# A change to a kernel

A Trainium2 kernel in raw Bass. Each change is traced through the code before it is run; then its result is given, and at the end why.

## The inputs

From the reference program:

~~~python
D_MODEL = 1024
BATCH = 1
SEQ = 512
DEPTH = 2
N_MIXERS = 2
N_POOL_LAYERS = (DEPTH + 1) // 2
N_MLA_LAYERS = DEPTH // 2
POOL_WINDOWS = (2, 4, 8, 16)
N_POOL_GROUPS = len(POOL_WINDOWS)
POOL_GROUP = D_MODEL // N_POOL_GROUPS
N_HEADS = D_MODEL // 128
QK_NOPE_DIM = 128
QK_ROPE_DIM = 64
V_HEAD_DIM = 128
Q_LORA_RANK = 3 * D_MODEL // 8
KV_LORA_RANK = D_MODEL // 8
QK_HEAD_DIM = QK_NOPE_DIM + QK_ROPE_DIM
ROPE_THETA = 10000.0
Q_BLOCK = 128
D_FF = ((8 * D_MODEL // 3 + 255) // 256) * 256
RMS_EPS = 1e-6
DEPTH_2 = 1
N_MIXERS_2 = 4
QBLOCK = 128
NORM_EPS = 1e-6
NEG_BIG = -1e30
F32 = jnp.float32
DA_HEADS = 8
DA_HEAD_DIM = 64
DA_IN_WIDTH = 3 * DA_HEADS * 2 * DA_HEAD_DIM
NSA_HEADS = 16
NSA_KV_GROUPS = 2
NSA_HEAD_DIM = 64
NSA_QBLOCK = 64
CMP_BLOCK = 32
CMP_STRIDE = 16
CMP_HIDDEN = 256
SEL_BLOCK = 64
N_SELECT = 8
WINDOW = 512
NSA_IN_WIDTH = NSA_HEADS * NSA_HEAD_DIM + 6 * NSA_KV_GROUPS * NSA_HEAD_DIM + 3 * NSA_HEADS
GDN_HEADS = 8
GDN_HEAD_DIM = 128
def setup_inputs(seed=0):
    out = dict(first_inputs(seed))
    for name, value in second_inputs(seed + 1).items():
        if name != "x":
            out[name + "_2"] = value
    return out
def setup_inputs(seed=0):
    import zlib
    import numpy as np
    out = dict(_drawn_inputs(seed))
    spreads = {}
    factors = {'mla_q_norm': 8.0,
     'mla_kv_norm': 6.359,
     'norm_ffn_2': 3.616,
     'da_q_norm_2': 3.797,
     'da_k_norm_2': 3.41,
     'da_subln_2': 3.66,
     'moe_b_group_2': 4.746,
     'moe_b_router_2': 7.007}
    for name, (base, spread) in spreads.items():
        noise = np.random.default_rng([zlib.crc32(name.encode()), seed]).standard_normal(out[name].shape)
        drawn = base * np.exp(spread * noise) if base else spread * noise
        out[name] = jnp.asarray(drawn.astype(out[name].dtype))
    for name, factor in factors.items():
        out[name] = (out[name] * factor).astype(out[name].dtype)
    return out
~~~

## The kernel

This version passes the check below. Parts that the changes do not touch are left out, as marked.

~~~python
from contextlib import ExitStack
from dataclasses import dataclass
import numpy as np
import concourse.bass as bass
from concourse import mybir
F32 = mybir.dt.float32
F32R = mybir.dt.float32r
I32 = mybir.dt.int32
U32 = mybir.dt.uint32
ALU = mybir.AluOpType
ACT = mybir.ActivationFunctionType
AX_X = mybir.AxisListType.X
P = 128
S = 512
T = S // P
D = 1024
C = D // P
# ... lines 18 to 20 left out
UNIT = 2048
SLOTS = 2
POOL_WINDOWS = (2, 4, 8, 16)
H = 8
# ... lines 25 to 27 left out
MLA_SCALE = 192.0 ** -0.5
ROPE_THETA = 10000.0
NEG = -1e30
# ... lines 31 to 38 left out
ROUNDS = S // P
U_POOL = 0
U_FFN0 = 1
FFN_UNITS = 3 * FC // 2
U_MLA = U_FFN0 + FFN_UNITS
U_MLA_OUT = U_MLA + 7
U_FFN1 = U_MLA + 11
U_DA = U_FFN1 + FFN_UNITS
U_DA_OUT = U_DA + 12
# ... lines 48 to 54 stand in the diff
    _at += _width
CONST_WIDTH = _at
BAND_WIDTH = 4 * (P + P + 16)
GAIN_COLS = {}
_at = 0
for _name, _width in (("mix0", C), ("ffn0", C), ("mix1", C), ("ffn1", C), ("mix2", C), ("moe", C),
                      ("q_lora", 3), ("kv_lora", 1), ("da_q", 1), ("da_k", 1), ("da_sub", 1)):
    GAIN_COLS[_name] = (_at, _width)
    _at += _width
GAIN_WIDTH = _at
@dataclass
class NormSems:
# ... lines 67 to 72 left out
    turned: object
# ... lines 74 to 79 left out
def down_unit(n):
    return 6 * n + 6 if n < E - 1 else 6 * n + 4
def constants():
    p = np.arange(P)
    out = np.zeros((P, CONST_WIDTH), np.float32)
    def put(name, value):
# ... lines 86 to 93 stand in the diff
    put("iota", np.broadcast_to(p[None, :], (P, P)))
    inv = np.float32(1.0) / np.float32(ROPE_THETA) ** (np.arange(0, ROPE, 2, dtype=np.float32) / np.float32(ROPE))
    put("inv_freq", inv[None, :])
    put("token1", p[:, None] + P * (np.arange(2 * T)[None, :] % T) + 1)
    put("priority", (G - np.arange(G))[None, :])
    put("turns", P * np.arange(ROUNDS + 1)[None, :])
    put("nobody", S + 1 + p[:, None])
    band = np.zeros((P, BAND_WIDTH), np.float32)
    for g, win in enumerate(POOL_WINDOWS):
        t, s = p[:, None], p[None, :]
        inside = (s - win < t) & (t <= s)
        first = np.where(inside, 1.0 / np.minimum(s + 1, win), 0.0) - (s == t)
        rest = np.where(inside, 1.0 / win, 0.0) - (s == t)
        s = np.arange(16)[None, :]
# ... lines 108 to 112 left out
def build_program(nc, stream, experts, x, positions, gains, rows, lams, router, consts, band, out, moe_rows):
    ctx = ExitStack()
    with ctx:
        def sb(name, shape, dt=F32, where=None):
            return (where or ctx).enter_context(nc.sbuf_tensor(name, shape, dt))
# ... lines 118 to 120 left out
        def sem(name):
            stage_sems.append(nc.alloc_semaphore(name))
            return stage_sems[-1]
        def recycle():
            nc.clear_and_free_semaphores(list(stage_sems))
            stage_sems.clear()
            nc.all_engine_barrier()
        PS = ctx.enter_context(nc.psum_tensor("PS", [P, 8, 512], F32))
# ... lines 129 to 136 stand in the diff
        AH = sb("AH", [P, C, S], F32R)
        AL = sb("AL", [P, C, S], F32R)
        wctx = ctx.enter_context(ExitStack())
        raw = sb("raw", [P, SLOTS, UNIT], where=wctx)
        WH = sb("WH", [P, SLOTS, UNIT], F32R, where=wctx)
        WL = sb("WL", [P, SLOTS, UNIT], F32R, where=wctx)
        def const(name):
            a, w = CONST_COLS[name]
            return cst[:, a:a + w]
# ... lines 146 to 148 left out
        ident = const("ident")
# ... lines 150 to 155 left out
        def load_unit(sp, u, turn=0):
# ... lines 157 to 159 left out
            src = stream[u, :, :] if isinstance(turn, int) else stream[bass.ds(v, 1), :, :].rearrange("a p n -> p (a n)")
            sp.dma_start(raw[:, u % SLOTS, :], src).then_inc(unit_landed[u % SLOTS], 16)
        def split_hi(act, u, turn=0):
            act.wait_ge(unit_landed[u % SLOTS], 16 * (u // SLOTS + 1) + 16 * turn)
            if u >= SLOTS:
                act.wait_ge(unit_used, u - SLOTS + 1 + SLOTS * turn)
            act.activation(WH[:, u % SLOTS, :], raw[:, u % SLOTS, :], ACT.Copy).then_inc(unit_hi, 1)
        def split_lo(dve, u, turn=0):
            dve.wait_ge(unit_hi, u + 1 + SLOTS * turn)
            dve.tensor_tensor(WL[:, u % SLOTS, :], raw[:, u % SLOTS, :], WH[:, u % SLOTS, :].bitcast(F32),
                              ALU.subtract).then_inc(unit_lo, 1)
# ... lines 171 to 174 left out
        def invert_root(block, tag, before_act, before_dve):
            meaned = sem(tag + "meaned")
            rooted = sem(tag + "rooted")
            inverted = sem(tag + "inverted")
            @block.scalar
            def _(act):
                before_act(act)
                act.wait_ge(meaned, 1)
                act.activation(rstd[:, 4:8], rstd[:, 0:4], ACT.Sqrt).then_inc(rooted, 1)
            @block.vector
            def _(dve):
                before_dve(dve)
                dve.tensor_scalar(rstd[:, 0:4], rstd[:, 0:4], 1.0 / D, EPS, ALU.mult, ALU.add).then_inc(meaned, 1)
                dve.wait_ge(rooted, 1)
                dve.reciprocal(rstd[:, 0:4], rstd[:, 4:8]).then_inc(inverted, 1)
                dve.wait_ge(inverted, 1)
        def normalize(block, tag, xs, gain_name=None, split=(), junk=None, tile_here=None,
# ... lines 192 to 197 left out
            turned = sem(tag + "turned")
            hi = sem(tag + "hi")
            lo = sem(tag + "lo")
            def squares_act(act):
                if junk is not None:
                    for n, t in enumerate(act_tiles):
# ... lines 204 to 206 left out
                        act.activation(junk[:, n % 2, :], X[:, t, :], ACT.Square,
                                       accum_out=rstd[:, t:t + 1]).then_inc(squared_a, 1)
# ... lines 209 to 219 left out
            def _(act):
                if meanwhile:
                    meanwhile[0](act)
                for u in split:
                    split_hi(act, u)
                if gain_name:
                    for c in range(C):
                        act.wait_ge(turned, c + 1)
                        act.activation(out_hi[:, c, :], PS[:, c, :], ACT.Copy,
                                       scale=gain_col(gain_name, c)).then_inc(hi, 1)
# ... lines 230 to 243 left out
            def _(pe):
                if gain_name:
                    for t in range(T):
                        pe.wait_ge(scaled, t + 1)
                        for c in range(C):
                            mm = pe.transpose(PS[:, c, t * P:(t + 1) * P], xs[:, t, c * P:(c + 1) * P], ident)
                            if t == T - 1:
                                mm.then_inc(turned, 1)
            return scaled, turned, lo
        def square_tile(act, b, n, t, junk=None):
            act.wait_ge(b.added, n + 1)
            if junk is None:
                junk = PS[:, 2 * t:2 * t + 2, :].rearrange("p a n -> p (a n)")
# ... lines 257 to 291 left out
        def pool_and_first_swiglu():
# ... lines 293 to 298 left out
            copied = sem("constants_copied")
# ... lines 300 to 306 left out
            mixed = sem("pool_mixed")
            b = norm_sems("n0")
            f = norm_sems("n1")
            with ExitStack() as tmp, nc.Block() as block:
# ... lines 311 to 321 left out
                def _(sp):
                    for t in range(T):
                        sp.dma_start(X[:, t, :], x[t * P:(t + 1) * P, :]).then_inc(tile_here[t], 16)
                    sp.dma_start(bands[:, :], band[:, :]).then_inc(tables_here, 16)
                    load_unit(sp, 0)
                    sp.dma_start(scale_row[:, :], rows[0:1, :].broadcast_to([P, D])).then_inc(row_here, 16)
                    load_unit(sp, 1)
                    sp.dma_start(cst[:, :], consts[:, :]).then_inc(consts_here, 16)
                    sp.dma_start(ffn_row[:, :], rows[3:4, :].broadcast_to([P, D])).then_inc(ffn_row_here, 16)
                    load_unit(sp, 2)
                    sp.dma_start(final_row[:, :], rows[1:2, :].broadcast_to([P, D])).then_inc(final_row_here, 16)
                @block.scalar
                def _(act):
                    act.dma_start(gain[:, :], gains[:, :]).then_inc(gains_here, 16)
                    act.wait_ge(gains_here, 16)
                    act.activation(spare[:, 0:1], gain[:, 0:1], ACT.Square).then_inc(copied, 1)
                    act.wait_ge(copied, 1)
                    act.activation(spare[:, 1:2], spare[:, 0:1], ACT.Sqrt).then_inc(copied, 1)
# ... lines 340 to 344 left out
                    def pooled_hi(t):
                        act.wait_ge(pooled, t + 1)
                        act.activation(AH[:, :, t * P:(t + 1) * P], tile_banks(t), ACT.Copy).then_inc(p_hi, 1)
                    pooled_hi(0)
                    act.wait_ge(w_scaled, 1)
                    for c in range(C):
                        w = slice(c * 256, (c + 1) * 256)
                        act.activation(WH[:, 0, w], raw[:, 0, w], ACT.Copy,
                                       scale=gain_col("mix0", c)).then_inc(unit_hi if c == C - 1 else w_hi, 1)
# ... lines 354 to 370 left out
                def _(dve):
# ... lines 372 to 383 left out
                    dve.tensor_tensor(w4, w4, scale_row[:, :].rearrange("p (g d) -> p g d", g=4).unsqueeze(2)
                                      .broadcast_to([P, 4, 2, 256]), ALU.mult).then_inc(w_scaled, 1)
# ... lines 386 to 398 left out
                    def add(t):
                        if t < T - 1:
                            dve.wait_ge(mixed, t + 1)
# ... lines 402 to 416 left out
                    tile_lo(dve, f, 1, 1)
                    add(3)
                    mean_tile(dve, f, 3, 3)
                    gain_tile(dve, f, 3, 3, rows_g, ffn_row)
                    split_lo(dve, 2)
# ... lines 422 to 429 stand in the diff
                    dve.tensor_scalar(gain[:, a:a + 1], gain[:, a:a + 1], 1.0 - LAMBDA_INIT, None,
                                      ALU.mult).then_inc(copied, 1)
                @block.tensor
                def _(pe):
                    pe.wait_ge(warmed, 1)
# ... lines 435 to 437 left out
                    for t in range(T):
                        pe.wait_ge(scaled, t + 1)
                        for c in range(C):
                            g = c // 2
                            acc = PS[:, 2 * t + c // 4, (c % 4) * P:(c % 4 + 1) * P]
# ... lines 443 to 450 left out
                    for t in range(T):
# ... lines 452 to 459 left out
                        mm.then_inc(mixed if t < T - 1 else unit_used, 1)
# ... lines 461 to 465 left out
        def square_sums(act, added, summed, junk, tiles):
            for n, t in enumerate(tiles):
# ... lines 468 to 470 left out
                act.activation(junk[:, n % 2, :], X[:, t, :], ACT.Square,
                               accum_out=rstd[:, t:t + 1]).then_inc(summed, 1)
# ... lines 473 to 499 left out
        def swiglu(block, tag, u0, silu, FH, FL, entered, meanwhile):
# ... lines 501 to 511 left out
            def _(act):
                act.sem_inc(gate_free, 2)
            @block.vector
            def _(dve):
                dve.sem_inc(up_free, 2)
                dve.sem_inc(h_lo, 1)
            @block.sync
            def _(sp):
                with nc.sync.Fori(0, n) as i:
                    for k in range(2):
                        load_unit(sp, u0 + 2 + k, i)
                for u in range(u0 + 2 * n + 2, u0 + FFN_UNITS + 2):
                    load_unit(sp, u)
            @block.tensor
            def _(pe):
                def pair(part, k, tokens):
# ... lines 528 to 533 left out
                for half in range(2):
                    tokens = slice(half * 256, half * 256 + 256)
                    pe.wait_ge(entered.lo, 2 * half + 2)
# ... lines 537 to 601 left out
        def mla_down(CTH, CTL, KR, rot, xs):
# ... lines 603 to 624 left out
            with ExitStack() as tmp, nc.Block() as block:
# ... lines 626 to 637 left out
                def _(sp):
                    sp.dma_start(pos[:, :], positions[:, :]).then_inc(rope_in, 16)
                    for u in range(U_MLA + 2, U_MLA + 5):
                        load_unit(sp, u)
                @block.tensor
                def _(pe):
# ... lines 644 to 674 left out
                    for t in range(T):
                        pe.wait_ge(scaled, 2 * (t + 1))
                        for c in range(4):
                            mm = pe.transpose(PS[:, 4 + c, t * P:(t + 1) * P], dn[:, t, c * P:(c + 1) * P], ident)
                            if t == T - 1:
                                mm.then_inc(turned, 1)
# ... lines 681 to 684 left out
                    mm.then_inc(turned, 1)
                @block.scalar
                def _(act):
# ... lines 688 to 690 left out
                    for t in range(T):
                        act.wait_ge(main_made, t + 1)
                        act.activation(dn[:, t, 0:Q_LORA], PS[:, t, 0:Q_LORA], ACT.Square,
                                       accum_out=sc[:, t:t + 1]).then_inc(squared, 1)
                        act.activation(dn[:, t, Q_LORA:512], PS[:, t, Q_LORA:512], ACT.Square,
                                       accum_out=sc[:, 4 + t:5 + t]).then_inc(squared, 1)
                    act.wait_ge(meaned, 2)
                    act.activation(sc[:, 8:16], sc[:, 0:8], ACT.Sqrt).then_inc(rooted, 1)
                    act.wait_ge(unit_used, U_MLA + 3)
                    act.activation(krt[0:ROPE, :], PS[0:ROPE, 4, :], ACT.Copy).then_inc(rope_made, 1)
                    act.wait_ge(rope_made, 2)
                    act.activation(kr[:, :, :, :].rearrange("p t a n -> p (t a n)"), PS[:, 5, 0:T * ROPE],
                                   ACT.Copy).then_inc(kr_copied, 1)
                    split_hi(act, U_MLA + 3)
                    for c in range(4):
                        act.wait_ge(turned, c + 1)
                        act.activation(CTH[:, c, :], PS[:, 4 + c, :], ACT.Copy,
                                       scale=gain_col("q_lora", c)).then_inc(hi, 1)
                    act.wait_ge(turned, 5)
                    act.activation(KR[:, :], PS[:, 0, :], ACT.Copy).then_inc(kr_out, 1)
                @block.vector
                def _(dve):
# ... lines 713 to 735 left out
                    dve.tensor_scalar(ang[:, 1, :, :], ang[:, 1, :, :], 0.5 * np.pi, None, ALU.add).then_inc(angle, 1)
# ... lines 737 to 740 left out
                    dve.wait_ge(squared, 2 * T)
# ... lines 742 to 744 left out
                    dve.reciprocal(sc[:, 0:8], sc[:, 8:16]).then_inc(inverted, 1)
                    dve.wait_ge(inverted, 1)
# ... lines 747 to 767 left out
        def mla_up(CTH, CTL, rot, QN, QR, KN, V):
            made = sem("mla_up_made")
            emptied = [sem("mla_up_emptied_act"), sem("mla_up_emptied_dve")]
            rotated = sem("mla_q_rotated")
            n_plain = 4 + 8 + 8 + 8
            with ExitStack() as tmp, nc.Block() as block:
                qr = sb("mla_qr", [P, T, 512], where=tmp)
                qrot = sb("mla_qrot", [P, T, H, 2, 32], where=tmp)
                qrm = sb("mla_qrm", [P, 2, 2, 512], where=tmp)
                def home(n):
# ... lines 778 to 789 stand in the diff
                        load_unit(sp, u)
                @block.tensor
                def _(pe):
                    for n in range(n_plain + 4):
                        if n >= 8:
                            pe.wait_ge(emptied[n % 2], (n - 8) // 2 + 1)
                        acc = PS[:, n % 8, :]
                        u = U_MLA + (3 if n < 4 else 4 if n < 8 else 5 if n < 12 else 6)
# ... lines 798 to 800 left out
                        if n < 4:
                            for c in range(3):
                                w = slice(c * 512, (c + 1) * 512)
# ... lines 804 to 817 left out
                        else:
                            for t in range(T):
                                pe.wait_ge(rotated, 4 * (t + 1))
                                src = qrot[:, t, 2 * (n - 28):2 * (n - 28) + 2, :, :]
# ... lines 822 to 828 left out
                def _(act):
                    split_hi(act, U_MLA + 4)
                    for n in range(0, n_plain + 4, 2):
                        act.wait_ge(made, n + 1)
                        dst, scale = home(n)
                        act.activation(dst, PS[:, n % 8, :], ACT.Copy, scale=scale).then_inc(emptied[0], 1)
                        if n in (4, 8, 12):
                            split_hi(act, U_MLA + 5 + (n - 4) // 4)
                @block.vector
                def _(dve):
                    split_lo(dve, U_MLA + 4)
                    for n in range(1, n_plain + 4, 2):
                        dve.wait_ge(made, n + 1)
                        dst, scale = home(n)
                        dve.tensor_scalar(dst, PS[:, n % 8, :], scale, None, ALU.mult).then_inc(emptied[1], 1)
                        if n in (5, 9, 13):
                            split_lo(dve, U_MLA + 5 + (n - 5) // 4)
                        if n in (5, 7, 9, 11):
                            t = (n - 5) // 2
                            dve.wait_ge(emptied[0], t // 2 + 1)
                            dve.wait_ge(emptied[1], t // 2 + 1)
                            if t >= 2:
                                dve.wait_ge(rotated, 4 * (t - 1))
                            for w in range(2):
                                dve.tensor_tensor(qrm[:, t % 2, w, :].rearrange("p (a n) -> p a n", n=32),
                                                  qr[:, t, :].rearrange("p (a n) -> p a n", n=32),
                                                  rot[:, w, t:t + 1, :].broadcast_to([P, 2 * H, 32]),
                                                  ALU.mult).then_inc(rotated, 1)
                            dve.wait_ge(rotated, 4 * t + 2)
                            by_sin, by_cos = (qrm[:, t % 2, w, :].rearrange("p (h a n) -> p h a n", a=2, n=32)
                                              for w in range(2))
                            dve.tensor_tensor(qrot[:, t, :, 0, :], by_cos[:, :, 0, :], by_sin[:, :, 1, :],
# ... lines 861 to 990 stand in the diff
            o_hi = sem("mo_hi")
            o_lo = sem("mo_lo")
            made = sem("mo_made")
            row_here = sem("ffn1_row_here")
            root_loaded = sem("mo_root_loaded")
            f = norm_sems("n3")
            with nc.Block() as block:
                def unit_into(pe, d, t):
                    u = u0 + d
                    for j in (2 * d, 2 * d + 1):
                        for half in range(2):
                            w = slice((j % 2) * D + half * 512, (j % 2) * D + half * 512 + 512)
                            mm = product(pe, PS[:, 2 * t + half, :], AH[:, j, t * P:(t + 1) * P],
# ... lines 1004 to 1007 left out
                def _(pe):
                    for t in range(T):
                        for c in range(C):
                            mm = pe.transpose(PS[:, c, t * P:(t + 1) * P], O[:, t, c * P:(c + 1) * P], ident)
                            if t == T - 1:
                                mm.then_inc(turned, 1)
# ... lines 1014 to 1022 left out
                def _(act):
                    for c in range(C):
                        act.wait_ge(turned, c + 1)
                        act.activation(AH[:, c, :], PS[:, c, :], ACT.Copy).then_inc(o_hi, 1)
                    for d in range(2, 4):
                        split_hi(act, u0 + d)
                @block.vector
                def _(dve):
                    for c in range(C):
                        dve.wait_ge(o_hi, c + 1)
                        dve.tensor_tensor(AL[:, c, :], PS[:, c, :], AH[:, c, :].bitcast(F32), ALU.subtract).then_inc(o_lo, 1)
                    for d in range(2, 4):
                        split_lo(dve, u0 + d)
                held.close()
                with ExitStack() as tmp:
# ... lines 1038 to 1044 left out
                    def _(sp):
                        sp.dma_start(ffn_row[:, :], rows[4:5, :].broadcast_to([P, D])).then_inc(row_here, 16)
                        for u in range(u0 + 2, U_FFN1 + 2):
                            load_unit(sp, u)
                    @block.tensor
                    def _(pe):
                        pe.wait_ge(unit_lo, u0 + 4)
                        for t in range(T):
                            mm = unit_into(pe, 2, t)
                            if t == T - 1:
                                mm.then_inc(unit_used, 1)
                            mm = unit_into(pe, 3, t)
                            mm.then_inc(made if t < T - 1 else unit_used, 1)
                            if t in (1, 2):
                                turn_tile(pe, f, t - 1, t - 1, rows_g)
                    @block.scalar
                    def _(act):
                        act.activation(spare[:, 3:4], ident[:, 0:1], ACT.Sqrt).then_inc(root_loaded, 1)
# ... lines 1063 to 1112 left out
            def _(dve):
                dve.wait_ge(final_row_here, 16)
                for t in range(T):
                    dve.scalar_tensor_tensor(X[:, t, :], X[:, t, :], rstd[:, t:t + 1], final_row[:, :], ALU.mult,
                                             ALU.mult).then_inc(gained, 1)
# ... lines 1118 to 1170 left out
            def _(sp):
                sp.dma_start(lam[:, :, :].rearrange("p a n -> p (a n)"),
                             lams.broadcast_to([P, 256])).then_inc(lam_here, 16)
                for u in range(U_DA + 2, U_DA + 6):
                    load_unit(sp, u)
                sp.wait_ge(gained, T)
                sp.dma_start(final_row[:, :], rows[2:3, :].broadcast_to([P, D])).then_inc(moe_gain_here, 16)
                for u in range(U_DA + 6, U_END):
                    load_unit(sp, u)
# ... lines 1180 to 1283 left out
                dve.tensor_scalar(unsloped[:, :], const("unslope"), gain_col("da_q"), None,
                                  ALU.mult).then_inc(lam_ready, 1)
# ... lines 1286 to 1325 left out
                def turn(j):
                    q = j % T
                    if j == 0:
                        pe.wait_ge(qk_here[0], 8)
                        pe.wait_ge(qk_here[1], 8)
                    pe.wait_ge(combined, j + 1)
                    if j >= 2:
                        pe.wait_ge(copied, j - 1)
                    for k in range(q + 1):
                        mm = pe.transpose(PS[:, 4 + j % 2, k * P:(k + 1) * P], buffer(j, 0)[:, k * P:(k + 1) * P], ident)
                    mm.then_inc(turned, 1)
                def weigh(j):
                    h, q = divmod(j, T)
                    pe.wait_ge(copied, j + 1)
                    if q == 0 and h >= 2:
                        pe.wait_ge(heads_out, h - 1)
                    for k in range(q + 1):
                        mm = pe.matmul(PS[:, 6 + h % 2, q * P:(q + 1) * P], turned_probs[:, j % 2, k * P:(k + 1) * P],
                                       V[:, k, h * P:(h + 1) * P], start=(k == 0), stop=(k == q))
                    mm.then_inc(weighed, 1)
# ... lines 1346 to 1468 left out
            def _(act):
                act.activation(spare[:, 3:4], ident[:, 0:1], ACT.Sqrt).then_inc(rooted, 1)
                act.wait_ge(step, 5)
                act.activation(stat[:, 1, :, :], stat[:, 0, :, :], ACT.Sqrt).then_inc(rooted, 1)
                for t in range(T):
                    act.wait_ge(b.turned, t + 1)
                    act.activation(AH[:, :, t * P:(t + 1) * P], tile_banks(t), ACT.Copy,
                                   scale=gain_col("da_sub")).then_inc(b.hi, 1)
                for d in range(2, 4):
                    split_hi(act, u0 + d)
                square_sums(act, added, sem("do_next_summed"), O, range(T))
# ... lines 1480 to 1571 left out
            def _(sp):
                sp.dma_start(wr[:, :, :].rearrange("p c n -> p (c n)"), router[0:P, :]).then_inc(here, 16)
                sp.dma_start(bias[:, :], router[P:P + 1, 0:20].broadcast_to([P, 20])).then_inc(here, 16)
                prefetch(sp, 0, 4)
                for t in range(T):
                    sp.wait_ge(gained, t + 1)
                    sp.dma_start(moe_rows[t * P:(t + 1) * P, :], rows_g[:, t, :]).then_inc(rows_stored, 16)
                sp.dma_start(moe_rows[S:S + P, :], rows_g[:, 0, :]).then_inc(rows_stored, 16)
                sp.dma_start(out[0:S, :].rearrange("(t p) d -> p t d", p=P), X[:, :, :]).then_inc(x_stored, 16)
                sp.dma_start(out[S:S + P, :], X[:, 0, :]).then_inc(x_stored, 16)
                prefetch(sp, 4, ERAW)
# ... lines 1583 to 1656 left out
                dve.tensor_scalar(both_r[:, T, :], const("iota")[:, 0:E], 0.0, None, ALU.mult).then_inc(selected, 1)
# ... lines 1658 to 1716 left out
                    ins = dve.tensor_scalar(onehot[:, k, :], const("iota"), slot[:, k:k + 1], None, ALU.is_equal)
# ... lines 1718 to 1731 left out
        def run_experts():
# ... lines 1733 to 1753 left out
            with ExitStack() as tmp, nc.Block() as block:
# ... lines 1755 to 1776 left out
                def _(sp):
                    sp.wait_ge(counted, 1)
                    final = sp.value_load(counts[0:1, 1:2], min_val=EUNITS // ERAW - 1,
                                          max_val=ROUNDS * EUNITS // ERAW - 1)
                    with nc.sync.Fori(0, final) as i:
                        following = (i + 1) % (EUNITS // ERAW)
                        for j in range(ERAW):
                            sp.wait_ge(unit_lo, ERAW * i + j + 1)
                            sp.dma_start(eraw[:, j, :],
                                         experts[bass.ds(following, 1), j, :, :].rearrange("a p n -> p (a n)")
                                         ).then_inc(landed[j], 16)
# ... lines 1788 to 1847 left out
                def _(act):
# ... lines 1849 to 1851 left out
                    with nc.scalar.Fori(0, rounds) as r:
# ... lines 1853 to 1868 left out
                        def y_out(n):
                            act.wait_ge(unit_used, EUNITS * r + down_unit(n) + 2 + ESLOTS)
                            act.wait_ge(y_free, E * r + n + 1)
                            act.activation(y[:, n % 2, :], PS[:, 5:7, :].rearrange("p a n -> p (a n)"), ACT.Copy,
                                           scale=share[:, n:n + 1]).then_inc(y_made, 1)
# ... lines 1874 to 1994 left out
        with ExitStack() as held:
            QN = sb("QN", [P, H, S], where=held)
            KN = sb("KN", [P, H, S], where=held)
            QR = sb("QR", [P, H // 2, S], where=held)
            KR = sb("KR", [P, S], where=held)
            V = sb("V", [P, T, D], where=held)
            with ExitStack() as tmp:
                CTH = sb("CTH", [P, 4, S], F32R, tmp)
                CTL = sb("CTL", [P, 4, S], F32R, tmp)
                rot = sb("rot", [P, 2, T, 32], where=tmp)
# ... lines 2005 to 2018 stand in the diff
        recycle()
        wctx.close()
        run_experts()
def lay_out(a):
    units = np.zeros((U_END, P, UNIT), np.float32)
    def chunks(w):
        return w.reshape(w.shape[0] // P, P, w.shape[1]).transpose(1, 0, 2)
    units[U_POOL] = a["pool_w"][0].reshape(4, 2, P, 256).transpose(2, 0, 1, 3).reshape(P, UNIT)
    for layer, u0 in ((0, U_FFN0), (1, U_FFN1)):
        for part, w in ((0, a["ffn_w_gate"][layer]), (1, a["ffn_w_up"][layer])):
            v = chunks(w).reshape(P, C, FC // 2, 256)
            units[u0 + part:u0 + FC:2] = v.transpose(2, 0, 1, 3).reshape(FC // 2, P, UNIT)
# ... lines 2031 to 2033 left out
    units[U_MLA] = w[:, 0:4, 0:512].reshape(P, UNIT)
# ... lines 2035 to 2086 left out
~~~

## The check

Each version is built for the chip and then run in the instruction-level simulator with its race detector on. The run must end, and the outputs must be finite and agree with the reference within bounds. A version can fail by a data race, a semaphore race, a deadlock, NaN or inf, wrong values, a read of memory that it has not written, or a refusal by the build. The simulator fills memory that was never written with NaN and refuses most reads of bytes that still belong to an earlier tile.

## Change 1, to the kernel above

~~~diff
--- before.py
+++ after.py
@@ -48,7 +48,7 @@
 U_END = U_DA + 16
 CONST_COLS = {}
 _at = 0
-for _name, _width in (("ident", P), ("causal", P), ("alibi", S), ("before", P), ("iota", P), ("unslope", H),
+for _name, _width in (("ident", P), ("causal", S), ("alibi", S), ("before", P), ("iota", P), ("unslope", H),
                       ("inv_freq", ROPE // 2), ("token1", 2 * T), ("priority", G), ("turns", ROUNDS + 1),
                        ("nobody", 1)):
     CONST_COLS[_name] = (_at, _width)
@@ -86,8 +86,8 @@
         a, w = CONST_COLS[name]
         out[:, a:a + w] = value
     put("ident", np.eye(P))
-    put("causal", np.where(p[None, :] <= p[:, None], 0.0, NEG))
     dist = p[:, None] + (S - P) - np.arange(S)[None, :]
+    put("causal", np.where(dist >= 0, 0.0, -NEG))
     put("alibi", np.where(dist >= 0, dist, -NEG))
     put("unslope", -(2.0 ** (8.0 * np.arange(1, H + 1) / H))[None, :])
     put("before", p[:, None] < p[None, :])
@@ -129,8 +129,6 @@
         X = sb("X", [P, T, D])
         cst = sb("cst", [P, CONST_WIDTH])
         gain = sb("gain", [P, GAIN_WIDTH])
-        identr = sb("identr", [P, P], F32R)
-        causalr = sb("causalr", [P, P], F32R)
         rstd = sb("rstd", [P, 8])
         spare = sb("spare", [P, 8])
         final_row = sb("final_row", [P, D])
@@ -422,8 +420,6 @@
                     tile_lo(dve, f, 2, 2)
                     tile_lo(dve, f, 3, 3)
                     dve.wait_ge(consts_here, 16)
-                    dve.tensor_copy(identr[:, :], ident).then_inc(copied, 1)
-                    dve.tensor_copy(causalr[:, :], const("causal")).then_inc(copied, 1)
                     a = GAIN_COLS["da_q"][0]
                     dve.tensor_scalar(gain[:, a:a + 1], gain[:, a:a + 1], 0.125, None, ALU.mult).then_inc(copied, 1)
                     a = GAIN_COLS["da_sub"][0]
@@ -778,12 +774,12 @@
                     if n < 4:
                         return qr[:, n, :], 1.0
                     if n < 12:
-                        return QN[:, n - 4, :], MLA_SCALE
+                        return QN[:, n - 4, :], -MLA_SCALE
                     if n < 20:
                         return KN[:, n - 12, :], 1.0
                     if n < 28:
                         return V[:, (n - 20) // 2, (n % 2) * 512:(n % 2 + 1) * 512], 1.0
-                    return QR[:, n - 28, :], MLA_SCALE
+                    return QR[:, n - 28, :], -MLA_SCALE
                 @block.sync
                 def _(sp):
                     for u in range(U_MLA + 5, U_MLA + 9):
@@ -861,130 +857,120 @@
                                               ALU.subtract).then_inc(rotated, 1)
                             dve.tensor_tensor(qrot[:, t, :, 1, :], by_cos[:, :, 1, :], by_sin[:, :, 0, :],
                                               ALU.add).then_inc(rotated, 1)
-        def attend(tag, maps, scores, V, O, units, prepare=None, head_squares=None):
-            scored = sem(tag + "scored")
-            maxed = sem(tag + "maxed")
-            exped = sem(tag + "exped")
-            factored = sem(tag + "factored")
-            combined = sem(tag + "combined")
-            turned = sem(tag + "turned")
-            copied = sem(tag + "copied")
-            weighed = sem(tag + "weighed")
-            emptied = sem(tag + "emptied")
-            ready = sem(tag + "ready")
-            squared = sem(tag + "squared")
-            N = H * T
-            ahead = 4 // maps
+        def mla_attend(QN, KN, QR, KR, V, O):
+            scored = sem("m_scored")
+            maxed = sem("m_maxed")
+            exped = sem("m_exped")
+            exp_loaded = sem("m_exp_loaded")
+            inverted = sem("m_inverted")
+            turned = sem("m_turned")
+            copied = sem("m_copied")
+            weighed = sem("m_weighed")
+            emptied = sem("m_emptied")
+            N = H // 2 * T
+            RING = 3
             with ExitStack() as tmp, nc.Block() as block:
-                probs = sb(tag + "probs", [P, 2, maps, S], where=tmp)
-                mixed = sb(tag + "mixed", [P, 2, S], where=tmp) if maps == 2 else None
-                turned_probs = sb(tag + "turned_probs", [P, 2, S], where=tmp)
-                neg_max = sb(tag + "neg_max", [P, N * maps], where=tmp)
-                total = sb(tag + "total", [P, N * maps], where=tmp)
-                factor = sb(tag + "factor", [P, N * maps], where=tmp)
-                junk = sb(tag + "junk", [P, 4, P], where=tmp) if head_squares is not None else None
-                neg_lambda, extra = prepare(tmp, block, ready) if prepare else (None, 0)
+                probs = sb("m_probs", [P, RING, 2, S], where=tmp)
+                turned_probs = sb("m_turned_probs", [P, 2, 2, S], where=tmp)
+                least = sb("m_least", [P, N, 2], where=tmp)
+                total = sb("m_total", [P, N, 2], where=tmp)
+                factor = sb("m_factor", [P, N, 2], where=tmp)
                 @block.tensor
                 def _(pe):
+                    def scores(i):
+                        pair, q = divmod(i, T)
+                        mine = slice(q * P, (q + 1) * P)
+                        keys = slice(0, (q + 1) * P)
+                        if i >= 2:
+                            pe.wait_ge(maxed, 2 * (i - 1))
+                        for m in range(2):
+                            half = slice(64 * m, 64 * m + 64)
+                            pe.matmul(PS[:, 2 * (i % 2) + m, keys], QR[half, pair, mine], KR[half, keys], start=True,
+                                      stop=False)
+                        for m in range(2):
+                            h = 2 * pair + m
+                            pe.matmul(PS[:, 2 * (i % 2) + m, keys], QN[:, h, mine], KN[:, h, keys], start=False,
+                                      stop=True).then_inc(scored, 1)
+                    def turn(j):
+                        for m in range(2):
+                            pe.wait_ge(exped, 2 * j + m + 1)
+                            if j >= 1:
+                                pe.wait_ge(copied, 2 * (j - 1) + m + 1)
+                            for k in range(j % T + 1):
+                                mm = pe.transpose(PS[:, 4 + m, k * P:(k + 1) * P],
+                                                  probs[:, j % RING, m, k * P:(k + 1) * P], ident)
+                            mm.then_inc(turned, 1)
+                    def weigh(j):
+                        pair, q = divmod(j, T)
+                        if q == 0 and pair:
+                            pe.wait_ge(emptied, T * (pair - 1) + 1)
+                        for m in range(2):
+                            h = 2 * pair + m
+                            pe.wait_ge(copied, 2 * j + m + 1)
+                            if j >= T:
+                                pe.wait_ge(emptied, j - T + 1)
+                            for k in range(q + 1):
+                                mm = pe.matmul(PS[:, 6 + m, q * P:(q + 1) * P],
+                                               turned_probs[:, j % 2, m, k * P:(k + 1) * P],
+                                               V[:, k, h * P:(h + 1) * P], start=(k == 0), stop=(k == q))
+                        mm.then_inc(weighed, 1)
+                    scores(0)
                     for i in range(N + 3):
+                        if i + 1 < N:
+                            scores(i + 1)
+                        if 0 <= i - 2 < N:
+                            turn(i - 2)
+                        if 0 <= i - 3 < N:
+                            weigh(i - 3)
+                @block.scalar
+                def _(act):
+                    act.activation(spare[:, 4:5], ident[:, 0:1], ACT.Exp).then_inc(exp_loaded, 1)
+                    for i in range(N + 2):
                         if i < N:
-                            h, q = divmod(i, T)
-                            if i >= ahead:
-                                pe.wait_ge(exped, maps * (i - ahead + 1))
-                            if i == 0 and extra:
-                                pe.wait_ge(ready, extra)
-                            for m in range(maps):
-                                scores(pe, h, q, m, PS[:, maps * (i % ahead) + m, 0:(q + 1) * P]).then_inc(scored, 1)
+                            w = (i % T + 1) * P
+                            for m in range(2):
+                                act.wait_ge(maxed, 2 * i + m + 1)
+                                act.activation(probs[:, i % RING, m, 0:w], probs[:, i % RING, m, 0:w], ACT.Exp,
+                                               bias=least[:, i, m:m + 1], scale=-1.0,
+                                               accum_out=total[:, i, m:m + 1]).then_inc(exped, 1)
                         j = i - 2
                         if 0 <= j < N:
-                            q = j % T
-                            pe.wait_ge(combined if maps == 2 else exped, j + 1)
+                            w = (j % T + 1) * P
                             if j >= 2:
-                                pe.wait_ge(copied, j - 1)
-                            src = mixed[:, j % 2, :] if maps == 2 else probs[:, j % 2, 0, :]
-                            for k in range(q + 1):
-                                mm = pe.transpose(PS[:, 4 + j % 2, k * P:(k + 1) * P], src[:, k * P:(k + 1) * P], ident)
-                            mm.then_inc(turned, 1)
-                        j = i - 3
-                        if 0 <= j < N:
-                            h, q = divmod(j, T)
-                            pe.wait_ge(copied, j + 1)
-                            if j >= 2:
-                                pe.wait_ge(emptied, j - 1)
-                            for k in range(q + 1):
-                                mm = pe.matmul(PS[:, 6 + j % 2, 0:P], turned_probs[:, j % 2, k * P:(k + 1) * P],
-                                               V[:, k, h * P:(h + 1) * P], start=(k == 0), stop=(k == q))
-                            mm.then_inc(weighed, 1)
-                @block.scalar
-                def _(act):
+                                act.wait_ge(weighed, j - 1)
+                            for m in range(2):
+                                act.wait_ge(turned, 2 * j + m + 1)
+                                act.activation(turned_probs[:, j % 2, m, 0:w], PS[:, 4 + m, 0:w],
+                                               ACT.Copy).then_inc(copied, 1)
+                        if i == 5:
+                            split_hi(act, U_MLA + 8)
+                @block.vector
+                def _(dve):
                     for i in range(N + 4):
                         if i < N:
                             w = (i % T + 1) * P
-                            for m in range(maps):
-                                n = maps * i + m
-                                act.wait_ge(maxed, n + 1)
-                                if i >= 2:
-                                    act.wait_ge(combined if maps == 2 else turned, i - 1)
-                                act.activation(probs[:, i % 2, m, 0:w], PS[:, maps * (i % ahead) + m, 0:w], ACT.Exp,
-                                               bias=neg_max[:, n:n + 1],
-                                               accum_out=total[:, n:n + 1]).then_inc(exped, 1)
-                        j = i - 2
-                        if 0 <= j < N:
-                            w = (j % T + 1) * P
-                            act.wait_ge(turned, j + 1)
-                            if j >= 2:
-                                act.wait_ge(weighed, j - 1)
-                            act.activation(turned_probs[:, j % 2, 0:w], PS[:, 4 + j % 2, 0:w],
-                                           ACT.Copy).then_inc(copied, 1)
-                        j = i - 4
-                        if 0 <= j < N and head_squares is not None:
-                            h, q = divmod(j, T)
-                            act.wait_ge(emptied, j + 1)
-                            if j >= 4:
-                                act.wait_ge(squared, j - 3)
-                            act.activation(junk[:, j % 4, :], O[:, q, h * P:(h + 1) * P], ACT.Square,
-                                           accum_out=head_squares[:, q, h:h + 1]).then_inc(squared, 1)
-                        if i == 1:
-                            for u in units:
-                                split_hi(act, u)
-                @block.vector
-                def _(dve):
-                    for i in range(N + 3):
-                        if i < N:
-                            w = (i % T + 1) * P
-                            for m in range(maps):
-                                n = maps * i + m
-                                dve.wait_ge(scored, n + 1)
-                                dve.tensor_reduce(neg_max[:, n:n + 1], PS[:, maps * (i % ahead) + m, 0:w], AX_X,
-                                                  ALU.max, negate=True).then_inc(maxed, 1)
+                            if i >= RING:
+                                dve.wait_ge(turned, 2 * (i - RING) + 2)
+                            for m in range(2):
+                                dve.wait_ge(scored, 2 * i + m + 1)
+                                dve.tensor_tensor_reduce(probs[:, i % RING, m, 0:w], PS[:, 2 * (i % 2) + m, 0:w],
+                                                         const("causal")[:, S - w:S], 1.0, -NEG * 1e8, ALU.add, ALU.min,
+                                                         least[:, i, m:m + 1]).then_inc(maxed, 1)
                         j = i - 1
                         if 0 <= j < N:
-                            n = maps * j
-                            w = (j % T + 1) * P
-                            dve.wait_ge(exped, maps * (j + 1))
-                            dve.reciprocal(factor[:, n:n + maps], total[:, n:n + maps]).then_inc(factored, 1)
-                            if maps == 2:
-                                dve.wait_ge(factored, 2 * j + 1)
-                                dve.scalar_tensor_tensor(factor[:, n + 1:n + 2], total[:, n:n + 1], neg_lambda,
-                                                         factor[:, n + 1:n + 2], ALU.mult,
-                                                         ALU.mult).then_inc(factored, 1)
-                                dve.wait_ge(factored, 2 * j + 2)
-                                if j >= 2:
-                                    dve.wait_ge(turned, j - 1)
-                                dve.scalar_tensor_tensor(mixed[:, j % 2, 0:w], probs[:, j % 2, 1, 0:w],
-                                                         factor[:, n + 1:n + 2], probs[:, j % 2, 0, 0:w], ALU.mult,
-                                                         ALU.add).then_inc(combined, 1)
-                        j = i - 3
+                            dve.wait_ge(exped, 2 * j + 2)
+                            dve.reciprocal(factor[:, j, :], total[:, j, :]).then_inc(inverted, 1)
+                        j = i - 4
                         if 0 <= j < N:
-                            h, q = divmod(j, T)
-                            n = maps * j
+                            pair, q = divmod(j, T)
                             dve.wait_ge(weighed, j + 1)
-                            dve.wait_ge(factored, maps * (j + 1))
-                            dve.tensor_scalar(O[:, q, h * P:(h + 1) * P], PS[:, 6 + j % 2, 0:P], factor[:, n:n + 1],
-                                              None, ALU.mult).then_inc(emptied, 1)
-                        if i == 1:
-                            for u in units:
-                                split_lo(dve, u)
+                            dve.wait_ge(inverted, j + 1)
+                            dve.tensor_tensor(O[:, q, 2 * pair * P:2 * (pair + 1) * P].rearrange("p (m d) -> p m d", m=2),
+                                              PS[:, 6:8, q * P:(q + 1) * P],
+                                              factor[:, j, :].unsqueeze(2).broadcast_to([P, 2, P]),
+                                              ALU.mult).then_inc(emptied, 1)
+                        if i == 7:
+                            split_lo(dve, U_MLA + 8)
         def mla_out_and_second_swiglu(O, held):
             u0 = U_MLA_OUT
             turned = sem("mo_turned")
@@ -2005,14 +1991,7 @@
                 mla_down(CTH, CTL, KR, rot, QN[:, :, :].rearrange("p (t a) s -> p t (a s)", t=T))
                 mla_up(CTH, CTL, rot, QN, QR, KN, V)
             O = sb("mla_O", [P, T, D], where=held)
-            def mla_scores(pe, h, q, m, acc):
-                keys = slice(0, (q + 1) * P)
-                mine = slice(q * P, (q + 1) * P)
-                half = slice((h % 2) * 64, (h % 2) * 64 + 64)
-                pe.matmul(acc, QN[:, h, mine], KN[:, h, keys], start=True, stop=False)
-                pe.matmul(acc, QR[half, h // 2, mine], KR[half, keys], start=False, stop=False)
-                return pe.matmul(acc[:, q * P:(q + 1) * P], identr[:, :], causalr[:, :], start=False, stop=True)
-            attend("m", 1, mla_scores, V, O, (U_MLA + 8,))
+            mla_attend(QN, KN, QR, KR, V, O)
             recycle()
             mla_out_and_second_swiglu(O, held)
         differential_attention()
~~~

### Trace

1. Hunks in order.
- `CONST_COLS`: "causal" widens from 128 to 512 columns, and `cst` grows 1536 bytes a partition.
- `constants`: "causal" is 0 where `dist >= 0`, otherwise +1e30.
- `identr`, `causalr` removed.
- Their two `tensor_copy` lines are removed, with two increments of `copied`.
- `home`: QN and QR are scaled by `-MLA_SCALE`.
- `attend` becomes `mla_attend`: 16 trips of two heads. Scores use banks 0 to 3, transposes banks 4 and 5, outputs banks 6 and 7. `probs` is a ring of 3, `turned_probs` a ring of 2.
- The call site drops `mla_scores`.

2. Removed copies. They carried no wait, and `dve.wait_ge(consts_here, 16)` stays. The printed wait `act.wait_ge(copied, 1)` follows ScalarE's own first increment. The VectorE increments come long after. Other waits on this `copied` and other uses of `identr` would be in lines left out. The printed later stages use `ident`.

3. Mask and values. The slice is `const("causal")[:, S - w:S]`, with w = 128(q+1). Local column c is s = 512 − w + c, so dist = p + 384 − s = p + 128q − c. For q=0 the key is kept when c ≤ p. For q=3 it is kept when c ≤ p + 384. That is the causal rule. Scores are negated, and masked entries become about 1e30. The minimum starts from 1e38, which is finite in fp32 (limit 3.4e38), and equals −max. Exp gets `scale=-1.0, bias=least`, giving exp(s − max), and masked entries give exp(−1e30) = 0. The diagonal contributes 1, so `total` ≥ 1 and the reciprocal is finite.

4. Operands. `tensor_tensor_reduce` has one PSUM tensor input and one SBUF input, and writes to SBUF. The Trainium skill, "PSUM — Partial Sum Buffer", allows VectorE one PSUM tensor input. The final `tensor_tensor` has [128,2,128] on all three operands, one of them in PSUM. The signature of `tensor_tensor_reduce` is not printed, so the argument order is read from the call. New SBUF: `probs` 12 KiB, `turned_probs` 8 KiB, against 4 + 4 KiB before. The total cannot be formed, because allocations are left out.

5. Score matmuls. For even i, m=0 writes bank 0 from partitions 0 to 63 and m=1 writes bank 1 from partitions 64 to 127. These are two row tiles in different banks, each with its own `start=True`. The QN matmul then accumulates into bank `2*(i%2)+m`. The start on bank 1 leaves the bits of bank 0 alone. Head 2·pair+m matches `QR[half, pair]`, as in `h % 2`, `h // 2` before.

6. Score banks. Can scores(i) overwrite what VectorE still reads? The wait is `pe.wait_ge(maxed, 2 * (i - 1))`. For i=2 it is 2, both reduces of trip 0 in banks 0 and 1. For i=9 it is 16, trip 7. For i=15 it is 28, trip 13. VectorE reads after `scored ≥ 2i+m+1`. At m=0 only bank `2*(i%2)` is read while TensorE writes the neighbouring bank.

7. `probs` ring. VectorE writes slot i%3, and ScalarE rewrites it in place after `maxed ≥ 2i+m+1`. TensorE reads it after `exped ≥ 2j+m+1`. For i=3, `turned ≥ 2` means both transposes of j=0 are complete, and they waited on the Exp. For i=15, `turned ≥ 26` covers j=12, slot 0. `least`, `total` and `factor` have a column per trip, and each read follows `maxed`, `exped` or `inverted`.

8. Banks 4 and 5 and `turned_probs`. turn(j), part m, waits for `copied ≥ 2(j-1)+m+1`, the previous copy out of that bank. For j=1, m=1 that value is 2. The copy waits for `turned ≥ 2j+m+1` and `weighed ≥ j-1`. For j=2 that is weigh(0), the last reader of slot 0. Widths agree at w, so no unwritten column is read.

9. Banks 6 and 7. Each trip writes columns 128q to 128q+127 of both banks, and VectorE reads them after `weighed ≥ j+1`.
- Same bytes: `pe.wait_ge(emptied, j - T + 1)`. For j=4 the value is 1, the read of j=0. For j=15 it is 12, the read of j=11. This is closed.
- The `q == 0` wait gives 1 for j=4 and 5 for j=8, the same values.
- Same bank: can weigh(1) write bank 6 while VectorE reads columns 0 to 127 for j=0? With j=1, neither `emptied` wait is issued. The order must come from another chain.

10. That chain, by hand. TensorE loop i issues scores(i+1), turn(i−2), weigh(i−3). So weigh(1) is in loop 4, after scores(5), which waits for `maxed ≥ 8`, the reduces of trip 3. VectorE loop i issues reduce(i), reciprocal(i−1), empty(i−4), so empty(0) comes in loop 4, after reduce(4). `maxed ≥ 8` says nothing about it. The ScalarE route: weigh(1) waits for copy(1) in ScalarE loop 3, after exp(3), again `maxed ≥ 8`. turn(2) waits for `exped ≥ 6`, which is earlier still. In the other direction, empty(0) waits for `weighed ≥ 1` only, besides `exped ≥ 8` and `scored ≥ 10`, all produced before weigh(1). The two are unordered.

11. Middle and last trips. weigh(6) waits for `emptied ≥ 3` and `maxed ≥ 18` (reduce(8)). empty(5) is in VectorE loop 9, which nothing covers. weigh(15) waits for `emptied ≥ 12`, while empty(14) raises it to 15. The pattern holds on every trip. The columns differ, but both cover all 128 partitions of banks 6 and 7. The Trainium skill, "PSUM — Partial Sum Buffer", states that a TensorE write and a VectorE read on one bank and quadrant collide even at disjoint columns. The old code alternated `6 + j % 2` behind `emptied ≥ j-1`. The later `weigh` alternates `6 + h % 2` behind `heads_out`. Here both banks are in use by both engines.

12. Deadlock. weigh(4), in TensorE loop 7, needs empty(0), from VectorE loop 4. That needs weigh(0) (loop 3), scores(4) (loop 3) and turn(1) (loop 3), all earlier. reduce(3) needs turn(0) in loop 2, which needs exp(0). scores(3) in that loop needs `maxed ≥ 4`, from reduce(1). Each wait points back. `split_hi` at i=5 waits on `unit_used` from `mla_up`, and `split_lo` at i=7 waits on that `split_hi`. Each semaphore has one incrementing engine, and `exp_loaded` is never waited on.

13. Weighing. Values, masks and rings close in steps 3 to 8, and no cycle appears. The fault shown by the printed lines is the missing order between weigh(j+1) and empty(j) on banks 6 and 7. It is absent on every schedule and is first met at weigh(1) against empty(0). Space and the new reduce call remain open, and a refusal of either would strike earlier, at the build, but nothing printed shows either failing. The forecast is a PSUM bank conflict reported as a data race. A pass follows only if the disjoint columns go unflagged.

Verdict before the run: it fails with a data race (chance of passing: 42 in 100).

### Result

The version failed with a data race.

~~~text
PsumBankConflict: PSUM bank conflict (core 0): PE WRITE(PS) and the earlier DVE READ(PS) both use PSUM bank 6, partitions 0-31, and nothing orders them: the earlier instruction is DVE instruction #250 and engine PE is only synchronized with DVE instructions through #243.
Prior Instruction I-2901 : DVE TensorTensor wait:S[m_inverted]>=1 out=[dt.float32@mla_O_set:[[4096, 128], [1, 256]]] in=[dt.float32@PS_set+3072:[[4096, 128], [512, 2], [1, 128]], dt.float32@m_factor_set:[[32, 128], [1, 2], [0, 128]]] op=AluOpType.mult  update:S[m_emptied]++1
Current Instruction I-2415 :  PE Matmult wait:S[m_copied]>=3 out=[dt.float32@PS_set+3200:[[4096, 128], [1, 128]]] in=[dt.float32@V_set:[[4096, 128], [1, 128]], dt.float32@m_turned_probs_set+1024:[[2048, 128], [1, 128]]] start_tensor_calc=True stop_tensor_calc=False tile_size=(128, 128) tile_position=(0, 0) 
~~~

## Trying a fix

Steps 9 to 11 found it. PE's `m_copied>=3` at PS+3200 is weigh(1), part 0, in bank 6; DVE's read at PS+3072 with `m_inverted>=1` is trip 0. Each weigh needs a wait for the previous trip's read, replacing both T-spaced waits.

~~~diff
--- before.py
+++ after.py
@@ -903,11 +903,9 @@
                     def weigh(j):
                         pair, q = divmod(j, T)
-                        if q == 0 and pair:
-                            pe.wait_ge(emptied, T * (pair - 1) + 1)
+                        if j >= 1:
+                            pe.wait_ge(emptied, j)
                         for m in range(2):
                             h = 2 * pair + m
                             pe.wait_ge(copied, 2 * j + m + 1)
-                            if j >= T:
-                                pe.wait_ge(emptied, j - T + 1)
                             for k in range(q + 1):
                                 mm = pe.matmul(PS[:, 6 + m, q * P:(q + 1) * P],
~~~

Before weigh(j) writes banks 6 and 7, `emptied >= j` proves every earlier read of them complete. The new wait sits in TensorE loop j+3. empty(j-1) needs weigh(j-1), and the reduce(j+3) ahead of it needs scores(j+3) and turn(j), both from loop j+2, so no cycle arises. Space is unchanged. What remains is a later race or wrong values, hidden until now by the early stop. Chance of passing: 87 in 100.

The patched version passed the check.

The run confirms that the added order removes the conflict and that no later fault was hidden; the patched version was not run on a chip. The patch cures the fault. One VectorE read takes banks 6 and 7 together and each `weigh` writes both, so with each trip's read following its own weighing, nothing weaker than `emptied >= j` would do in this layout. It gives up the overlap of a weighing with the previous trip's emptying.

## Why change 1 failed

The rule is in the message and in the Trainium skill, "PSUM — Partial Sum Buffer": two engines on one bank and quadrant collide even at disjoint columns, raising an error and corrupting reads. A chip would be harmed whenever the two overlap (not run). The old `attend` was protected by `6 + j % 2` behind `emptied ≥ j-1`.

The trace in hindsight. The forecast was right. Steps 9 and 10 decided it, and their account of the missing order holds. One clause of step 10 is false: its list of the waits ahead of the emptying of trip 0 says "only", but it leaves out `inverted ≥ 1`, which the message shows, and `turned ≥ 4`. Neither depends on `weigh(1)`, so the conclusion stands. One clause of step 3 is false too: the diagonal entry need not contribute 1, since its exp(s − max) is 1 only where it is the row's maximum. The largest kept score contributes the 1, and the diagonal only ensures that each row keeps a key, so `total` ≥ 1 still holds.

Step 2 rested on left-out lines for other waits on `copied` and other uses of `identr`. Step 4 read the argument order of `tensor_tensor_reduce` from the call and could not form the space total. The patched version keeps those lines and passed, which settles these doubts for the check. Step 13's doubt is settled too: disjoint columns are flagged. The trace named no second fault.

To carry over. When a change repacks matmul outputs so that successive trips write different columns of the same PSUM bank, check each write against every other engine's accesses, reads and writes, to the same bank and 32-partition quadrant. A wait that only covers reuse of the same bytes can leave them unordered.
